# A change to a kernel

A Trainium2 kernel in raw Bass. Each change is traced through the code before it is run; then its result is given, and at the end why.

## The inputs

From the reference program:

~~~python
D_MODEL = 1024
BATCH = 1
SEQ = 256
DEPTH = 2
GDN_HEADS = 8
GDN_DK = 128
GDN_DV = 128
GDN_QK = GDN_HEADS * GDN_DK
GDN_WIDTH = GDN_HEADS * GDN_DV
GDN_CONV_CH = 2 * GDN_QK + GDN_WIDTH
CONV_WIDTH = 5
CHUNK = 64
DIFF_HEADS = 8
DIFF_DH = 64
DIFF_DV = 2 * DIFF_DH
DIFF_QK = DIFF_HEADS * 2 * DIFF_DH
DIFF_WIDTH = DIFF_HEADS * DIFF_DV
Q_BLOCK = 128
ROPE_THETA = 500000.0
ROPE_DIM = DIFF_DH // 4
EPS = 1e-6
_SEG = (GDN_QK, GDN_QK, GDN_WIDTH, 4 * GDN_HEADS, GDN_WIDTH,
        DIFF_QK, DIFF_QK, DIFF_WIDTH, DIFF_WIDTH, D_MODEL, D_MODEL)
N_IN = sum(_SEG)
SPLIT_IDX = tuple(sum(_SEG[:i + 1]) for i in range(len(_SEG) - 1))
DEPTH_2 = 1
MIX_WIDTH = D_MODEL
POOL_WIDTH = MIX_WIDTH // 2
POOL_WINDOWS = (2, 4, 8, 16)
N_POOL_GROUPS = len(POOL_WINDOWS)
POOL_GROUP_DIM = POOL_WIDTH // N_POOL_GROUPS
ATTN_WIDTH = MIX_WIDTH - POOL_WIDTH
HEAD_DIM = 64
N_ATTN_HEADS = ATTN_WIDTH // HEAD_DIM
DILATED_BRANCHES = ((128, 1), (512, 4), (2048, 16))
ATTN_BLOCK = 128
def setup_inputs(seed=0):
    out = dict(first_inputs(seed))
    for name, value in second_inputs(seed + 1).items():
        if name != "x":
            out[name + "_2"] = value
    return out
def setup_inputs(seed=0):
    import zlib
    import numpy as np
    out = dict(_drawn_inputs(seed))
    spreads = {}
    factors = {'diff_subln_w': 3.834,
     'b_router_2': 2.678,
     'b_gate_up_2': 8.0,
     'b_down_2': 8.0,
     'g_ple_2': 7.592}
    for name, (base, spread) in spreads.items():
        noise = np.random.default_rng([zlib.crc32(name.encode()), seed]).standard_normal(out[name].shape)
        drawn = base * np.exp(spread * noise) if base else spread * noise
        out[name] = __import__('jax').numpy.asarray(drawn.astype(out[name].dtype))
    for name, factor in factors.items():
        out[name] = (out[name] * factor).astype(out[name].dtype)
    return out
~~~

## The kernel

This version passes the check below. Parts that the changes do not touch are left out, as marked.

~~~python
import math
from contextlib import ExitStack
import numpy as np
import concourse.bass as bass
from concourse import mybir
F32 = mybir.dt.float32
I32 = mybir.dt.int32
ALU = mybir.AluOpType
ACT = mybir.ActivationFunctionType
AXX = mybir.AxisListType.X
P = 128
S = 256
NT = S // P
D = 1024
KC = D // P
DEPTH = 2
H = 8
PAIRS = 4
NB = 512
# ... lines 20 to 27 left out
GATES = Z_B + D
BASE = 16
LOW, TOP = 4, 3
EPS = 1e-6
NE = 32
# ... lines 33 to 39 stand in the diff
NEG = -1e30
DIFF_SCALE = 64 ** -0.5
C_ID, C_TRI, C_STRICT, C_IOTA, C_LVL = 0, 128, 384, 512, 640
# ... lines 43 to 46 left out
C_N = C_MISC + 12
V_NORM, V_MIX, V_FFN, V_PLE, V_FIN, V_POOL, V_N = 0, 16, 24, 32, 40, 48, 52
GRAM_UNITS = (1, 3, 4, 6)
# ... lines 50 to 55 stand in the diff
    c = np.zeros((P, C_N), np.float32)
    c[:, C_ID:C_ID + P] = j == i
# ... lines 58 to 77 left out
    band = np.zeros((S, 4, S), np.float32)
    for g, w in enumerate((2, 4, 8, 16)):
        for t in range(S):
            band[max(0, t - w + 1):t + 1, g, t] = np.float32(1.0) / np.float32(min(t + 1, w))
            band[t, g, t] -= 1.0
    q = np.arange(S)[:, None]
# ... lines 84 to 89 stand in the diff
        if dist < 0 or (dist > 128 and dist % 4):
            oh[32, m] = NEG
# ... lines 92 to 98 stand in the diff
        def sb(name, shape, dt=F32):
            return ctx.enter_context(nc.sbuf_tensor(name, shape, dt))
        sems = {}
        def s(name):
            if name not in sems:
# ... lines 104 to 111 stand in the diff
            return next(s(name) for name, signals in ONCE.items() if signal in signals)
        def await_once(eng, signal):
            for name, signals in ONCE.items():
                if signal in signals:
                    eng.wait_ge(s(name), signals.index(signal) + 1)
        class Steps:
# ... lines 118 to 121 left out
            def do(self, ins):
                self.n += 1
                ins.then_inc(self.sem, 1)
            def fence(self, but=0):
                self.eng.wait_ge(self.sem, self.base + self.n - but)
            def link(self, ins):
                self.do(ins)
                self.fence()
            def ended(self, n):
                assert self.n == n, (self.n, n)
        ds = bass.ds
# ... lines 133 to 140 left out
        ring = sb("ring", [P, RING * KC * NB])
        x = sb("x", [P, NT, D])
        hT = sb("hT", [P, KC, S])
        c_main = sb("c_main_sb", [P, C_N])
        ident = c_main[:, C_ID:C_ID + P]
        tri = c_main[:, C_TRI:C_TRI + 2 * P].rearrange("p (d j) -> p d j", d=2)
        strict = c_main[:, C_STRICT:C_STRICT + P]
        iota = c_main[:, C_IOTA:C_IOTA + P]
# ... lines 149 to 155 left out
        ones = sb("ones", [P, P])
        vec = sb("vec", [P, V_N])
        conv_wT = sb("conv_wT", [P, DEPTH * TAPS * CB])
        small = sb("small", [P, 64])
        eps, one1, ss, rstd = small[:, 0:1], small[:, 1:2], small[:, 4:6], small[:, 6:8]
# ... lines 161 to 176 left out
        rounds_i = sb("rounds_i", [P, 1], I32)
# ... lines 178 to 182 left out
        def view(at, n):
            return region[:, at:at + n]
# ... lines 185 to 191 left out
        ybT = view(2 * NT * D, KC * S).rearrange("p (k t) -> p k t", k=KC)
        mT = view(6144, KC * S).rearrange("p (k t) -> p k t", k=KC)
        W0 = 12384
        def wk(n, k=1):
            return view(W0 + int(n * NB), int(k * NB))
# ... lines 197 to 203 stand in the diff
        def qkv_unit(u):
            return conv_b[:, 2 * u:2 * u + 2, PAD:PAD + S]
# ... lines 206 to 230 left out
        T, V = units(T_f), units(V_f)
# ... lines 232 to 235 left out
        qs, oh = qsoh[:, 0:2, :], qsoh[:, 2:4, :]
# ... lines 237 to 243 left out
        band = view(6144, 2048).rearrange("p (t g c) -> p t g c", t=NT, g=4)
        mixT = view(8192, 2048).rearrange("p (k t) -> p k t", k=KC)
        pooledT = view(10240, 1024)
        count = view(11264, 512)
        wpool = view(11776, 512).rearrange("p (g c) -> p g c", g=4)
        bout = view(12288, 1024)
        bias2 = view(13312, 4096)
        qkT2 = view(17920, 512)
# ... lines 252 to 260 stand in the diff
        actT = view(6656, 512).rearrange("p (c h t) -> p c h t", c=4, h=2)
        CT, Pg = view(7168, 256).rearrange("p (t c) -> p t c", t=NT), view(7424, 256).rearrange("p (t c) -> p t c", t=NT)
        P1 = view(7680, 128).rearrange("p (t c) -> p t c", t=NT)
        wr = view(7872, 256).rearrange("p (k e) -> p k e", k=KC)
        def te(at):
            return view(at, NT * NE).rearrange("p (t e) -> p t e", t=NT)
        logits, m_gt, m_eq, msk, gates, pre0, pre1, ranks = (te(8128 + 64 * n) for n in range(8))
        top8 = view(8640, 16).rearrange("p (t e) -> p t e", t=NT)
        rt = view(8656, 16)
        gatesT = view(8672, 256)
# ... lines 271 to 283 stand in the diff
        LAYER_TILES, seen = [], [0] * SLOTS
        for pos in range(26):
            slot = pos % LAYER_SLOTS
            LAYER_TILES.append((slot, seen[slot]))
# ... lines 288 to 294 stand in the diff
            elif pos < 12:
                c = Q_B + (pos - 6) * NB
# ... lines 297 to 316 left out
        lay = "(k p) n -> p k n"
        @block.sync
        def _(sp):
            def load(dst, src, name, **kw):
                sp.dma_start(dst, src, **kw).then_inc(s(name), 16)
# ... lines 322 to 327 left out
            def gain_rows():
                for row, name in ((V_MIX, "g_mix_2"), (V_FFN, "g_ffn_2"), (V_PLE, "g_ple_2"), (V_FIN, "final_norm_w")):
                    src = a[name] if name != "final_norm_w" else a[name].rearrange("(l n) -> l n", l=1)
# ... lines 331 to 335 left out
            read = {}
            def load_tile(dst, src, slot, reader):
                if slot in read:
                    sp.wait_ge(s(read[slot][0]), read[slot][1])
                load(dst, src, f"w_in_slot{slot}")
                read[slot] = reader
            for l in range(DEPTH):
                for pos in range(26):
                    slot = LAYER_TILES[pos][0]
# ... lines 345 to 353 left out
                    if pos == 5:
                        sp.wait_ge(s("gpT_sb"), l + 1)
                        load(rows_scratch, gpT, "rows_stored")
                        sp.wait_ge(s("rows_stored"), 16 * (l + 1))
# ... lines 358 to 360 left out
                    if l == 0 and pos == 6:
                        sp.wait_ge(s("bias_rows"), H)
# ... lines 363 to 365 left out
            sp.wait_ge(s("z_gated"), 8 * DEPTH)
# ... lines 367 to 374 left out
            sp.wait_ge(s("x_added"), 4 * DEPTH)
            load(band, a["c_band"].rearrange("(t p) (g c) -> p t g c", p=P, g=4), "mix_in")
            load(count.rearrange("p (t c) -> p t c", t=NT), a["c_count"].rearrange("(t p) c -> p t c", p=P), "mix_in")
            load(wpool, a["w_pool_2"][0].rearrange("g p c -> p g c"), "mix_in")
            sp.wait_ge(s("bias_stored"), 32)
            sp.wait_ge(s("x_final"), NT)
# ... lines 381 to 438 stand in the diff
                    for kp in range(4):
                        for kk in range(2):
# ... lines 441 to 446 stand in the diff
                for k in range(n_k):
                    mm = pe.matmul(dst, lhs(k), w(k), start=(k == 0), stop=(k == n_k - 1))
                return mm
            def blk(ap):
                return lambda t, k: ap[:, t, k * P:(k + 1) * P]
            await_once(pe, "ones_set")
            pe.wait_ge(s("vec_in"), 16 * 2)
            pe.transpose(pb[0][:, 0:V_MIX], wk(0)[0:V_MIX, 0:P], ident[0:V_MIX, 0:V_MIX]).then_inc(once("vec_ps"), 1)
# ... lines 455 to 458 left out
            last.then_inc(once("taps_ps"), 1)
            for l in range(DEPTH):
# ... lines 461 to 467 left out
                if l == 0:
                    await_once(pe, "taps_sb")
# ... lines 470 to 709 left out
            def z2_part(i, parts):
                t, slot = i % 2, MIX_SLOTS[i // 2]
# ... lines 712 to 780 left out
            def mix_out(u, parts):
                t, g = divmod(u, 2)
                slot = MIX_SLOTS[4 + g]
                if parts[0] == 0:
                    await_once(pe, "pmixed")
                    if t == 0:
                        pe.wait_ge(s(f"w_in_slot{slot}"), 16 * LOADED[slot])
# ... lines 788 to 831 left out
            turned_out(3)
            mix_out(3, range(4, 7))
# ... lines 834 to 858 stand in the diff
                        mm = pe.matmul(pb[3][hf * 64:(hf + 1) * 64, :], P1[:, t, :], h2[:, t, hf * NB:(hf + 1) * NB],
                                       start=(t == 0), stop=(t == 1))
                mm.then_inc(s("gather_ps"), 1)
            def turn_gathered():
                for c in range(4):
                    mm = pe.transpose(pb[3][:, c * P:(c + 1) * P], Xs4[:, c // 2, c % 2, :], ident)
                mm.then_inc(s("XT_ps"), 1)
            def combine():
                for hf in range(2):
                    for t in range(NT):
# ... lines 869 to 903 stand in the diff
                mm.then_inc(s("CT_ps"), 1)
                pe.wait_ge(s("act"), i + 1)
                for c in range(4):
                    mm = pe.transpose(pb[0][:, c * P:(c + 1) * P], gm4[:, c, :], ident)
                mm.then_inc(s("actT_ps"), 1)
                pe.wait_ge(s("X_sb"), i + 2)
                turn_gathered()
# ... lines 911 to 941 stand in the diff
            in_layer = Steps(act, "act_layer_steps")
            in_head = Steps(act, "act_head_steps")
            in_merge = Steps(act, "act_merge_steps")
            def copies16(n, scale, bank=0):
                for j, kp in enumerate((0, 2)):
                    act.wait_ge(s("tr_ps"), 4 * n + kp + 1)
                    for kk in range(2):
                        k = 2 * kp + kk
                        dst, sc = scale(k)
                        last = act.activation(dst, pb[bank + kp][:, kk * S:(kk + 1) * S], ACT.Copy, scale=sc)
                    last.then_inc(s("tr_act"), 1)
# ... lines 953 to 959 left out
            def ss_rstd(steps):
                steps.link(act.activation(rstd, ss, ACT.Ln, bias=eps, scale=1.0 / D))
                act.activation(rstd, rstd, ACT.Exp, scale=-0.5).then_inc(s("rstd"), 1)
            def hT_with(at):
                return lambda k: (hT[:, k, :], vec[:, at(k)])
            for l in range(DEPTH):
                for off, n, src in ((R_ALOG, 16, a["a_log"][l:l + 1].rearrange("o d h -> o (d h)")),
# ... lines 967 to 969 left out
                    act.dma_start(rows[:, l * R_N + off:l * R_N + off + n], src.broadcast_to([P, n])).then_inc(s("rows_in"), 16)
            act.dma_start(c_main[:, C_MISC:C_N], a["c_main"][:, C_MISC:C_N]).then_inc(s("rows_in"), 16)
            act.dma_start(pos_i[:, :], a["positions"][0].rearrange("(t p) -> p t", p=P), allow_slow_non_contiguous=True).then_inc(s("rows_in"), 16)
            act.preload_act_table_set("natural_log_exp_and_others")
            await_once(act, "vec_ps")
            act.activation(vec[:, 0:V_MIX], pb[0][:, 0:V_MIX], ACT.Copy).then_inc(once("vec_sb"), 1)
            await_once(act, "taps_ps")
            act.activation(conv_wT[:, 0:TAPS * CB], pb[1][:, 0:TAPS * CB], ACT.Copy)
            act.activation(conv_wT[:, TAPS * CB:2 * TAPS * CB], pb[1][:, P:P + TAPS * CB], ACT.Copy).then_inc(once("taps_sb"), 1)
            await_once(act, "vec_sb")
# ... lines 980 to 984 left out
            await_once(act, "ones_set")
            for l in range(DEPTH):
# ... lines 987 to 1053 left out
                for u in range(12):
                    act.wait_ge(s("seg_ps"), l * 12 + u + 1)
                    dst = (qb, kb, vb)[u // 4]
                    act.activation(dst[:, u % 2, (u // 2 % 2) * NB:(u // 2 % 2 + 1) * NB], pb[u % 4][:, :], ACT.Copy,
                                   scale=rstd[:, u % 2:u % 2 + 1]).then_inc(s("seg_sb"), 1)
# ... lines 1059 to 1187 left out
            def pair_qk(i):
# ... lines 1189 to 1191 left out
                act.activation(qkT2, pb[4][:, :], ACT.Copy).then_inc(s("at_qkT"), 1)
# ... lines 1193 to 1205 left out
            def pair_oT(i):
                act.wait_ge(s("at_qkT_ps"), DEPTH * H + PAIRS + i + 1)
                act.activation(mixT[:, 4 + i, :], pb[4][:, 0:S], ACT.Copy).then_inc(s("at_qkT"), 1)
# ... lines 1209 to 1217 left out
            await_once(act, "pool_ps")
            act.activation(pooledT[:, 0:NB], pb[2][:, :], ACT.Copy)
            act.activation(pooledT[:, NB:2 * NB], pb[3][:, :], ACT.Copy).then_inc(once("pooled"), 1)
            await_once(act, "pmix_ps")
            for g in range(4):
                last = act.activation(mixT[:, g, :], pb[2 + g // 2][:, (g % 2) * S:(g % 2 + 1) * S], ACT.Copy,
                                      scale=vec[:, V_POOL + g:V_POOL + g + 1])
            last.then_inc(once("pmixed"), 1)
# ... lines 1226 to 1235 left out
            copies16(9, lambda k: (hT[:, k, :], vec[:, V_FFN + k:V_FFN + k + 1]))
            row_rstd(me, h2, "x_mixed")
            await_once(act, "top_neg")
# ... lines 1239 to 1246 stand in the diff
            def turned(n):
                act.wait_ge(s("XT_ps"), n)
# ... lines 1249 to 1280 stand in the diff
        @block.vector
        def _(dve):
            me = Steps(dve, "dve_steps")
# ... lines 1284 to 1288 left out
            def copies16(n, scale, bank=0):
                for kp in (1, 3):
                    dve.wait_ge(s("tr_ps"), 4 * n + kp + 1)
                    for kk in range(2):
                        dst, sc = scale(2 * kp + kk)
                        src = pb[bank + kp][:, kk * S:(kk + 1) * S]
                        last = dve.tensor_copy(dst, src) if sc is None else dve.tensor_scalar(dst, src, sc, None, ALU.mult)
                    last.then_inc(s("tr_dve"), 1)
            def normed(dst, n, row, signal):
                dve.wait_ge(s("rstd"), n)
                for t in range(NT):
                    dve.scalar_tensor_tensor(dst[:, t, :], x[:, t, :], rstd[:, t:t + 1], row, ALU.mult, ALU.mult).then_inc(s(signal), 1)
# ... lines 1301 to 1305 left out
            dve.tensor_scalar(ones[:, 0:1], ones[:, 0:1], 1.0, None, ALU.mult).then_inc(once("ones_set"), 1)
            await_once(dve, "ones_set")
            await_once(dve, "vec_sb")
            def angle_rows():
# ... lines 1310 to 1325 left out
                dve.tensor_scalar(sinb[:, :, :], sinb[:, :, :], 1.0, None, ALU.mult).then_inc(once("angles"), 1)
# ... lines 1327 to 1343 left out
            for l in range(DEPTH):
# ... lines 1345 to 1374 left out
                def conv_unit(u):
# ... lines 1376 to 1378 left out
                    for j in range(TAPS):
                        for m in range(2):
                            b = 2 * u + m
                            src, dst = conv_b[:, b, j:j + S], conv_o[u % 2][:, m * S:(m + 1) * S]
# ... lines 1383 to 1671 left out
                for u in range(4):
                    dve.wait_ge(s("xo_ps"), 4 * l + u + 1)
                    xs = x[:, u // 2, (u % 2) * NB:(u % 2 + 1) * NB]
# ... lines 1675 to 1727 left out
            for u in range(4):
                dve.wait_ge(s("xm_ps"), u + 1)
                xs = x[:, u // 2, (u % 2) * NB:(u % 2 + 1) * NB]
                dve.tensor_tensor(xs, xs, pb[MIX_BANKS[u]][:, :], ALU.add).then_inc(s("x_mixed"), 1)
            dve.wait_ge(s("x_mixed"), 4)
# ... lines 1733 to 1739 stand in the diff
            for t in range(NT):
                r2.do(dve.scalar_tensor_tensor(logits[:, t, :], pb[0][:, t * NE:(t + 1) * NE], rstd[:, t:t + 1], brow, ALU.mult, ALU.add))
            r2.fence()
# ... lines 1743 to 1745 left out
            dve.tensor_scalar(rt[:, 0:2].unsqueeze(2), top8[:, :, 0:1], -1.0, None, ALU.mult).then_inc(once("top_neg"), 1)
# ... lines 1747 to 1752 left out
            src, dst = m_eq, pre0
            for sh in (1, 2, 4, 8, 16):
                r2.do(dve.tensor_copy(dst[:, :, 0:sh], src[:, :, 0:sh]))
                r2.link(dve.tensor_tensor(dst[:, :, sh:NE], src[:, :, sh:NE], src[:, :, 0:NE - sh], ALU.add))
                src, dst = dst, (pre1 if dst is pre0 else pre0)
            for t in range(NT):
# ... lines 1759 to 1788 stand in the diff
            n_items = dve.snap(rounds * NE)
            NX = (ROUNDS + 1) * NE
            with dve.Fori(0, n_items) as i:
                in_moe.start(i * 2)
                dve.wait_ge(s("gather_ps"), i + 1)
                for t in range(NT):
                    ins = dve.tensor_scalar(Pg[:, t, :], iota, rkx_f[:, ds(i + t * NX, 1)], gx_f[:, ds(i + t * NX, 1)], ALU.is_equal, ALU.mult)
                ins.then_inc(s("onehot_g"), 1)
# ... lines 1797 to 1841 stand in the diff
        @block.gpsimd
        def _(pool):
            for l in range(DEPTH):
                hb = l * H
                pool.wait_ge(s("b_rows_in"), 16 * (l + 1))
                for n in range(H):
                    E4 = E_all[:, n].rearrange("p (d t) c -> p d t c", d=2)
                    pool.wait_ge(s("gd_ex"), hb + n + 1)
                    pool.tensor_tensor(E4, E4, tri.unsqueeze(2).broadcast_to([P, 2, NT, P]), ALU.mult).then_inc(s("gd_em"), 1)
# ... lines 1851 to 1853 left out
                for n in range(H):
                    pool.wait_ge(s("gd_kkd"), hb + n + 1)
                    for q in range(TOP):
                        if hb + n > 0:
                            pool.wait_ge(s("gd_v_ps"), (hb + n - 1) * TOP + q + 1)
                        pool.tensor_tensor(Lv[q].rearrange("p (d t) c -> p d t c", d=2),
                                           LT_all[:, n].rearrange("p (d t) c -> p d t c", d=2),
                                           lvl[:, q].unsqueeze(2).broadcast_to([P, 2, NT, P]), ALU.mult).then_inc(s("gd_lvl"), 1)
# ... lines 1862 to 1878 left out
~~~

## The check

Each version is built for the chip and then run in the instruction-level simulator with its race detector on. The run must end, and the outputs must be finite and agree with the reference within bounds. A version can fail by a data race, a semaphore race, a deadlock, NaN or inf, wrong values, a read of memory that it has not written, or a refusal by the build. The simulator fills memory that was never written with NaN and refuses most reads of bytes that still belong to an earlier tile.

## Change 1, to the kernel above

~~~diff
--- before.py
+++ after.py
@@ -33,7 +33,9 @@
 TOPK = 4
 CAP = 64
 ROUNDS = S // CAP
-SLOTS = 6
+SLOTS = 8
+SEQ = (4, 3, 2, 1, 6, 7, 0, 5)
+GROUP = 4
 RING = 5
 LAYER_SLOTS = 3
 ROPE_HALF = 8
@@ -50,6 +52,8 @@
 V_BANK = (0, 0, 1)
 GATE_BANKS = ((4, 6), (5, 7))
 MIX_BANKS = (2, 3, 5, 6)
+PLE_BANKS = (0, 1, 3, 2)
+PLE_UNITS = ((0, 0, 0, 512), (0, 1, 0, 512), (1, 0, 0, 512), (1, 1, 0, 256), (1, 1, 256, 256))
 def shape_constants():
     j = np.arange(P)[:, None]
     i = np.arange(P)[None, :]
@@ -84,6 +88,8 @@
     k = np.arange(S)[None, :]
     d = q - k
     count = ((d >= 0) & (d <= 128)).astype(np.float32) + ((d >= 0) & (d % 4 == 0)) + ((d >= 0) & (d % 16 == 0))
+    one_of = np.zeros((P, (ROUNDS + 1) * NE), np.float32)
+    one_of[np.arange(P)[:, None] % NE == np.arange((ROUNDS + 1) * NE)[None, :] % NE] = 1.0
     oh = np.zeros((33, 512), np.float32)
     for m in range(512):
         dist = 255 - m
@@ -92,7 +98,7 @@
             continue
         b = dist if dist < 16 else min(31, 16 + int(math.log(dist / 16) / math.log(2048 / 16) * 16))
         oh[b, m] = 1.0
-    return {"c_main": c, "c_band": band.reshape(S, 4 * S), "c_count": count.astype(np.float32), "c_bucket": oh}
+    return {"c_main": c, "c_band": band.reshape(S, 4 * S), "c_count": count.astype(np.float32), "c_bucket": oh, "c_one_of": one_of}
 def block_kernel(nc, a, out):
     ctx = ExitStack()
     with ctx:
@@ -104,8 +110,8 @@
                 sems[name] = ctx.enter_context(nc.semaphore(name))
             return sems[name]
         ONCE = {
-            "pe_once": ("vec_ps", "taps_ps", "gain_ps", "pool_ps", "pmix_ps", "logits_ps", "rank_ps", "gatesT_ps", "pT_ps"),
-            "act_once": ("vec_sb", "taps_sb", "lam_exp", "sincos", "gain_sb", "pooled", "pmixed", "gate_exp", "gatesT", "pT_sb"),
+            "pe_once": ("vec_ps", "taps_ps", "gain_ps", "pool_ps", "pmix_ps", "logits_ps", "rank_ps", "count_ps", "pT_ps", "gatesT_ps"),
+            "act_once": ("vec_sb", "taps_sb", "lam_exp", "sincos", "gain_sb", "pooled", "pmixed", "gate_exp", "pT_sb", "gatesT"),
             "dve_once": ("ones_set", "lam_sums", "angles", "mix_gain", "top_neg", "mask_sb", "gates_sb"),
         }
         def once(signal):
@@ -197,7 +203,7 @@
         def units(ap):
             return ap.rearrange("p (u c) -> p u c", c=P)
         def slot_mem(slot):
-            return ring[:, slot * KC * NB:(slot + 1) * KC * NB] if slot < RING else view(19552, KC * NB)
+            return ring[:, slot * KC * NB:(slot + 1) * KC * NB] if slot < RING else view((19552, 11360, 15456)[slot - RING], KC * NB)
         def slot_w(slot):
             return slot_mem(slot).rearrange("p (k n) -> p k n", k=KC)
         LT_all, E_all = (slot_mem(3 + n).rearrange("p (h u c) -> p h u c", h=H, u=4) for n in range(2))
@@ -252,9 +258,11 @@
         aT2 = units(view(18432, 1024))
         p2 = [view(4096 + n * 1024, 1024) for n in range(2)]
         h2 = view(0, 2048).rearrange("p (t c) -> p t c", t=NT)
-        bpad = view(2048, 1024)
+        ptok = view(2048, 512).rearrange("p (t c) -> p t c", t=NT)
+        pT = view(2560, 512).rearrange("p (k t) -> p k t", k=2)
         Xs = view(3072, 512)
         Xs4 = Xs.rearrange("p (q m k) -> p q k m", q=2, k=2)
+        one_of, chosen = view(3584, (ROUNDS + 1) * NE), view(3744, CAP)
         XT = view(4096, 512).rearrange("p (c h t) -> p c h t", c=4, h=2)
         gm, uc, sg, ysb = (view(4608 + n * NB, NB) for n in range(4))
         gm4 = gm.rearrange("p (m k) -> p k m", k=4)
@@ -271,13 +279,12 @@
         rkx = view(8928, 320).rearrange("p (t e) -> p t e", t=NT)
         gx = view(9248, 320).rearrange("p (t e) -> p t e", t=NT)
         rkx_f, gx_f = view(8928, 320), view(9248, 320)
-        brow = view(9568, 32)
-        b_down = view(9600, 1024)
+        brow = view(7808, 32)
+        biases = view(9600, 1024)
         grow = view(6144, 1024)
-        ptok = view(11648, 512).rearrange("p (t c) -> p t c", t=NT)
-        pT = view(12160, 512).rearrange("p (k t) -> p k t", k=2)
-        pl = [view(12672 + n * NB, NB) for n in range(4)]
-        xn3 = view(14720, 2048).rearrange("p (t c) -> p t c", t=NT)
+        pl = [view(3072 + n * NB, NB) for n in range(4)]
+        xn3 = view(0, 2048).rearrange("p (t c) -> p t c", t=NT)
+        grow_g = view(5120, 1024)
         grow_l = view(16768, 1024)
         pb = [ctx.enter_context(nc.psum_tensor(f"bank{n}", [P, NB], F32)) for n in range(8)]
         block = ctx.enter_context(nc.Block())
@@ -288,7 +295,7 @@
             seen[slot] += 1
         PER_LAYER = seen
         MIX_SLOTS = (4, 3, 2, 1, 0, 5)
-        LOADED = [DEPTH * n + 1 for n in PER_LAYER]
+        LOADED = [DEPTH * n + (k < 6) for k, n in enumerate(PER_LAYER)]
         def tile_src(l, pos):
             if pos < 6:
                 c = pos * NB
@@ -381,58 +388,62 @@
             for t in range(NT):
                 src = bass.AP(scratch.tensor, 255 - t * P, [[NB - 1, P], [P * NB, H], [1, S]])
                 load(bias2.rearrange("p (h t k) -> p h t k", h=H, t=NT)[:, :, t, :], src, "mix_in")
-            def bias_rows_in(row):
-                for g in range(2):
-                    load(bpad[32 * g:32 * g + 1, :], row[:, g * D:(g + 1) * D], "bias_in")
-            def expert(e, i, slots=range(6)):
-                for j in slots:
-                    if i is None and j in read:
-                        sp.wait_ge(s(read[j][0]), read[j][1])
-                    if j < 4:
-                        src = gate_up_src[ds(e * D + j * 256, 256), :].rearrange("(p k) n -> p (k n)", k=2)
-                    else:
-                        src = down_src[ds(e * D + (j - 4) * 512, 512), :].rearrange("(p k) n -> p (k n)", k=4)
-                    if i is not None:
-                        sp.wait_ge(s({3: "gate_up_ps", 5: "y_ps"}.get(j, f"w_used{j}")), i)
-                    load(slot_mem(j), src, f"w_in_slot{j}")
-                    if i is not None and j == 3:
-                        bias_rows_in(bgu[ds(e, 1), :])
             gate_up_src = a["w_gate_up_2"][0].rearrange("e d n -> (e d) n")
             down_src = a["w_down_2"][0].rearrange("e d n -> (e d) n")
-            bgu = a["b_gate_up_2"][0]
-            expert(0, None, (1, 2, 3, 4))
+            def expert_tile(T, e):
+                j, slot = T % 6, SEQ[T % 8]
+                if j < 4:
+                    src = gate_up_src[ds(e * D + j * 256, 256), :].rearrange("(p k) n -> p (k n)", k=2)
+                else:
+                    src = down_src[ds(e * D + (j - 4) * 512, 512), :].rearrange("(p k) n -> p (k n)", k=4)
+                load(slot_mem(slot), src, f"w_in_slot{slot}")
+            for T in range(4):
+                sp.wait_ge(s(read[SEQ[T]][0]), read[SEQ[T]][1])
+                expert_tile(T, 0)
             await_once(sp, "pooled")
+            load(wr, a["w_router_2"][0].rearrange("(k p) e -> p k e", p=P), "ffn_in")
+            load(brow, a["b_router_2"].broadcast_to([P, NE]), "ffn_in")
             load(grow, a["g_ffn_2"].broadcast_to([P, D]), "g_ffn_in")
             sp.wait_ge(s("x_mixed"), 4)
-            load(wr, a["w_router_2"][0].rearrange("(k p) e -> p k e", p=P), "ffn_in")
-            load(brow, a["b_router_2"].broadcast_to([P, NE]), "ffn_in")
-            load(b_down[0:NE, :], a["b_down_2"][0], "ffn_in")
-            expert(0, None, (0, 5))
+            expert_tile(4, 0)
+            load(biases[0:NE, :], a["b_down_2"][0], "bias_in")
+            for g in range(2):
+                load(biases[NE * (g + 1):NE * (g + 2), :], a["b_gate_up_2"][0, :, g * D:(g + 1) * D], "bias_in")
+            load(one_of, a["c_one_of"], "bias_in")
+            for T in range(5, 8):
+                expert_tile(T, T // 6)
             load(ptok, a["p_2"][0, 0].rearrange("(t p) c -> p t c", p=P), "ple_in")
-            load(grow_l, a["g_final_2"].rearrange("(o n) -> o n", o=1).broadcast_to([P, D]), "ple_in")
-            bias_rows_in(bgu[0:1, :])
+            for T in range(8, 6 * GROUP):
+                sp.wait_ge(s("tile_used"), T + 1)
+                expert_tile(T, T // 6)
             sp.wait_ge(s("rounds_known"), 1)
             rounds = sp.value_load(rounds_i[0:1, 0:1], min_val=1, max_val=ROUNDS)
+            n_groups = sp.snap(rounds * (NE // GROUP))
+            with sp.Fori(1, n_groups) as r:
+                e = sp.snap(r % (NE // GROUP))
+                for T in range(6 * GROUP):
+                    sp.wait_ge(s("tile_used"), r * (6 * GROUP) + (T + 1))
+                    expert_tile(T, e * GROUP + T // 6)
             n_items = sp.snap(rounds * NE)
-            with sp.Fori(1, n_items) as i:
-                e = sp.snap(i % NE)
-                expert(e, i)
+            sp.wait_ge(s("tile_used"), n_items * 6 + 1)
+            load(slot_mem(SEQ[0])[:, 0:2048].rearrange("p (k n) -> p k n", k=2), a["w_ple_proj_2"][0].rearrange(lay, p=P), f"w_in_slot{SEQ[0]}")
             for n in range(2):
-                sp.wait_ge(s(f"w_used{n}"), n_items)
-                load(slot_w(n), a["w_ple_gate_2"][0, :, n * NB:(n + 1) * NB].rearrange(lay, p=P), f"w_in_slot{n}")
-            sp.wait_ge(s("w_used2"), n_items)
-            load(slot_mem(2)[:, 0:2048].rearrange("p (k n) -> p k n", k=2), a["w_ple_proj_2"][0].rearrange(lay, p=P), "w_in_slot2")
-            for t in range(NT):
-                sp.wait_ge(s("y_final"), t + 1)
-                load(out[0][t * P:(t + 1) * P, :], x[:, t, :], "stored")
-            sp.wait_ge(s("stored"), 16 * NT)
+                sp.wait_ge(s("tile_used"), n_items * 6 + (2 + n))
+                load(slot_w(SEQ[1 + n]), a["w_ple_gate_2"][0, :, n * NB:(n + 1) * NB].rearrange(lay, p=P), f"w_in_slot{SEQ[1 + n]}")
+            sp.wait_ge(s("y_sb"), n_items)
+            load(grow_g, a["g_final_2"].rearrange("(o n) -> o n", o=1).broadcast_to([P, D]), "ple_in")
+            for u in range(4):
+                t, g = divmod(u, 2)
+                sp.wait_ge(s("y_final"), u + 1)
+                load(out[0][t * P:(t + 1) * P, g * NB:(g + 1) * NB], x[:, t, g * NB:(g + 1) * NB], "stored")
+            sp.wait_ge(s("stored"), 16 * 4)
         @block.tensor
         def _(pe):
             def w_wait(l, pos):
                 slot, k = LAYER_TILES[pos]
                 pe.wait_ge(s(f"w_in_slot{slot}"), 16 * (l * PER_LAYER[slot] + k + 1))
                 return slot_w(slot)
-            def transpose16(src, n, ready=None, bank=0):
+            def transpose16(src, n, ready=None, bank=0, between=None):
                 for t in range(NT):
                     if ready:
                         pe.wait_ge(s(ready[0]), ready[1] + t * ready[2])
@@ -441,6 +452,8 @@
                             last = pe.transpose(pb[bank + kp][:, (2 * kk + t) * P:(2 * kk + t + 1) * P], src(t, 2 * kp + kk), ident)
                         if t == NT - 1:
                             last.then_inc(s("tr_ps"), 1)
+                if between:
+                    between()
                 pe.wait_ge(s("tr_act"), 2 * (n + 1))
                 pe.wait_ge(s("tr_dve"), 2 * (n + 1))
             def product(dst, lhs, w, n_k=KC):
@@ -834,25 +847,16 @@
             for u in range(4):
                 mix_out(u, range(7, 8))
             transpose16(blk(x), 9, ("x_mixed", 2, 2))
-            pe.wait_ge(s("ffn_in"), 16 * 3)
+            pe.wait_ge(s("ffn_in"), 16 * 2)
             for t in range(NT):
                 mm = product(pb[0][:, t * NE:(t + 1) * NE], lambda k: hT[:, k, t * P:(t + 1) * P], lambda k: wr[:, k, :])
             mm.then_inc(once("logits_ps"), 1)
             await_once(pe, "mask_sb")
-            pe.matmul(pb[1][:, 0:NE], strict, msk[:, 0, :], start=True, stop=True)
+            pe.matmul(pb[1][:, 0:NE], strict, msk[:, 0, :], start=True, stop=True).then_inc(s("tile_used"), len(SEQ))
             pe.matmul(pb[1][:, NE:2 * NE], strict, msk[:, 1, :], start=True, stop=False)
-            pe.matmul(pb[1][:, NE:2 * NE], ones[:, :], msk[:, 0, :], start=False, stop=True)
-            pe.matmul(pb[1][:, 2 * NE:3 * NE], ones[:, :], msk[:, 0, :], start=True, stop=False)
-            pe.matmul(pb[1][:, 2 * NE:3 * NE], ones[:, :], msk[:, 1, :], start=False, stop=True).then_inc(once("rank_ps"), 1)
-            await_once(pe, "gates_sb")
-            for t in range(NT):
-                mm = pe.transpose(pb[2][0:NE, t * P:(t + 1) * P], gates[:, t, :], ident)
-            mm.then_inc(once("gatesT_ps"), 1)
-            await_once(pe, "gatesT")
-            for t in range(NT):
-                for g in range(2):
-                    pe.matmul(pb[4 + 2 * t + g][:, :], gatesT[0:NE, t * P:(t + 1) * P], b_down[0:NE, g * NB:(g + 1) * NB],
-                              start=True, stop=False, skip_group_check=True)
+            pe.matmul(pb[1][:, NE:2 * NE], ones[:, :], msk[:, 0, :], start=False, stop=True).then_inc(once("rank_ps"), 1)
+            pe.matmul(pb[7][:, 0:NE], ones[:, :], msk[:, 0, :], start=True, stop=False)
+            pe.matmul(pb[7][:, 0:NE], ones[:, :], msk[:, 1, :], start=False, stop=True).then_inc(once("count_ps"), 1)
             def gather():
                 for t in range(NT):
                     for hf in range(2):
@@ -869,35 +873,49 @@
                         mm = pe.matmul(pb[4 + 2 * t + hf][:, :], CT[hf * 64:(hf + 1) * 64, t, :], ysb[hf * 64:(hf + 1) * 64, :],
                                        start=False, stop=False, skip_group_check=True)
                 mm.then_inc(s("combined"), 1)
-            pe.wait_ge(s("onehot"), 1)
-            pe.wait_ge(s("h2_sb"), NT)
-            gather()
-            pe.wait_ge(s("X_sb"), 1)
-            turn_gathered()
-            pe.wait_ge(s("rounds_known"), 1)
-            rounds = pe.value_load(rounds_i[0:1, 0:1], min_val=1, max_val=ROUNDS)
-            n_items = pe.snap(rounds * NE)
-            with pe.Fori(0, n_items) as i:
+            def down_biases():
+                await_once(pe, "gates_sb")
+                await_once(pe, "pT_sb")
+                pe.wait_ge(s("rounds_known"), 1)
+                for t in range(NT):
+                    mm = pe.transpose(pb[2][0:NE, t * P:(t + 1) * P], gates[:, t, :], ident)
+                mm.then_inc(once("gatesT_ps"), 1)
+                await_once(pe, "gatesT")
+                for t in range(NT):
+                    for g in range(2):
+                        pe.matmul(pb[4 + 2 * t + g][:, :], gatesT[0:NE, t * P:(t + 1) * P], biases[0:NE, g * NB:(g + 1) * NB],
+                                  start=True, stop=False, skip_group_check=True)
+            def expert(r, q):
+                i = r * GROUP + q
+                first = isinstance(r, int) and i == 0
+                def weights(j):
+                    T = 6 * q + j
+                    slot = SEQ[T % 8]
+                    pe.wait_ge(s(f"w_in_slot{slot}"), 16 * (LOADED[slot] + 1 + T // 8 + r * (6 * GROUP // 8)))
+                    return slot_mem(slot)
                 pe.wait_ge(s("XT_sb"), i + 1)
-                pe.wait_ge(s("y_sb"), i + 1)
-                pe.wait_ge(s("bias_in"), 32 * (i + 1))
+                pe.wait_ge(s("chosen"), i + 1)
                 for hf in range(2):
                     for g in range(2):
-                        pe.matmul(pb[g][hf * 64:(hf + 1) * 64, :], ones[32 * g:32 * g + 1, 0:64],
-                                  bpad[32 * g:32 * g + 1, hf * NB:(hf + 1) * NB], start=True, stop=False)
+                        rows_of = slice(NE * (g + 1), NE * (g + 2))
+                        pe.matmul(pb[g][hf * 64:(hf + 1) * 64, :], chosen[rows_of, :], biases[rows_of, hf * NB:(hf + 1) * NB],
+                                  start=True, stop=False)
                 for j in range(4):
-                    pe.wait_ge(s(f"w_in_slot{j}"), 16 * (LOADED[j] + 1 + i))
-                    wj = slot_mem(j).rearrange("p (k n) -> p k n", k=2)
+                    wj = weights(j).rearrange("p (k n) -> p k n", k=2)
                     for kk in range(2):
                         for g in range(2):
                             for hf in range(2):
                                 c = g * D + hf * NB
                                 mm = pe.matmul(pb[g][hf * 64:(hf + 1) * 64, :], XT[:, 2 * (j % 2) + kk, j // 2, :], wj[:, kk, c:c + NB],
                                                start=False, stop=(j == 3 and kk == 1))
-                    mm.then_inc(s("gate_up_ps" if j == 3 else f"w_used{j}"), 1)
+                    mm.then_inc(s("tile_used"), 1)
                 pe.wait_ge(s("onehot"), i + 2)
                 gather()
-                combine()
+                if first:
+                    down_biases()
+                else:
+                    pe.wait_ge(s("y_sb"), i)
+                    combine()
                 pe.wait_ge(s("onehot_g"), i + 1)
                 for t in range(NT):
                     mm = pe.transpose(pb[2][:, t * P:(t + 1) * P], Pg[:, t, :], ident)
@@ -911,31 +929,53 @@
                 pe.wait_ge(s("CT_sb"), i + 1)
                 pe.wait_ge(s("actT_sb"), i + 1)
                 for j in range(2):
-                    pe.wait_ge(s(f"w_in_slot{4 + j}"), 16 * (LOADED[4 + j] + 1 + i))
-                    wj = slot_mem(4 + j).rearrange("p (k n) -> p k n", k=4)
+                    wj = weights(4 + j).rearrange("p (k n) -> p k n", k=4)
                     for c in range(4):
                         for hf in range(2):
                             mm = pe.matmul(pb[2][hf * 64:(hf + 1) * 64, :], actT[:, c, j, :], wj[:, c, hf * NB:(hf + 1) * NB],
                                            start=(j == 0 and c == 0), stop=(j == 1 and c == 3))
-                    mm.then_inc(s("y_ps" if j == 1 else "w_used4"), 1)
-            pe.wait_ge(s("y_sb"), n_items + 1)
-            combine()
-            pe.wait_ge(s("ple_in"), 16 * 2)
+                    mm.then_inc(s("tile_used"), 1)
+            pe.wait_ge(s("onehot"), 1)
+            pe.wait_ge(s("h2_sb"), NT)
+            gather()
+            pe.wait_ge(s("ple_in"), 16)
             for t in range(NT):
                 for k in range(2):
-                    mm = pe.transpose(pb[3][:, k * S + t * P:k * S + (t + 1) * P], ptok[:, t, k * P:(k + 1) * P], ident)
+                    mm = pe.transpose(pb[2][:, k * S + t * P:k * S + (t + 1) * P], ptok[:, t, k * P:(k + 1) * P], ident)
             mm.then_inc(once("pT_ps"), 1)
-            await_once(pe, "pT_sb")
-            transpose16(blk(x), 10, ("x_moe", 2, 2))
-            pe.wait_ge(s("w_in_slot2"), 16 * (LOADED[2] + 1 + n_items))
-            wp = slot_mem(2)[:, 0:2048].rearrange("p (k n) -> p k n", k=2)
-            for t in range(NT):
-                for g in range(2):
-                    if t == 0:
-                        pe.wait_ge(s(f"w_in_slot{g}"), 16 * (LOADED[g] + 1 + n_items))
-                    product(pb[2 * g + t][:, :], lambda k: hT[:, k, t * P:(t + 1) * P], lambda k: slot_w(g)[:, k, :]).then_inc(s("ple_ps"), 1)
-                    product(pb[4 + 2 * g + t][:, :], lambda k: pT[:, k, t * P:(t + 1) * P],
-                            lambda k: wp[:, k, g * NB:(g + 1) * NB], 2).then_inc(s("ple_ps"), 1)
+            pe.wait_ge(s("X_sb"), 1)
+            turn_gathered()
+            for q in range(GROUP):
+                expert(0, q)
+            rounds = pe.value_load(rounds_i[0:1, 0:1], min_val=1, max_val=ROUNDS)
+            n_groups = pe.snap(rounds * (NE // GROUP))
+            with pe.Fori(1, n_groups) as r:
+                for q in range(GROUP):
+                    expert(r, q)
+            n_items = pe.snap(rounds * NE)
+            per_slot = pe.snap(rounds * (6 * NE // 8))
+            def ple_weights(n):
+                pe.wait_ge(s(f"w_in_slot{SEQ[n]}"), 16 * (LOADED[SEQ[n]] + 1 + per_slot))
+            wp = slot_mem(SEQ[0])[:, 0:2048].rearrange("p (k n) -> p k n", k=2)
+            def ple_rows(u):
+                t, g = divmod(u, 2)
+                product(pb[PLE_BANKS[u]][:, :], lambda k: pT[:, k, t * P:(t + 1) * P],
+                        lambda k: wp[:, k, g * NB:(g + 1) * NB], 2).then_inc(s("ple_ps"), 1)
+            ple_weights(0)
+            ple_rows(0)
+            pe.wait_ge(s("y_sb"), n_items)
+            combine()
+            ple_rows(1)
+            ple_rows(2)
+            pe.wait_ge(s("x_moe"), 4)
+            transpose16(blk(x), 10, None, 4, lambda: ple_rows(3))
+            for u, (t, g, c, n) in enumerate(PLE_UNITS):
+                if u < 2:
+                    ple_weights(1 + g)
+                if u >= 4:
+                    pe.wait_ge(s("ple_low"), u - 3)
+                product(pb[4 + u % 4][:, 0:n], lambda k: hT[:, k, t * P:(t + 1) * P],
+                        lambda k: slot_w(SEQ[1 + g])[:, k, c:c + n]).then_inc(s("ple_ps"), 1)
         @block.scalar
         def _(act):
             me = Steps(act, "act_steps")
@@ -1239,8 +1279,6 @@
             for t in range(NT):
                 last = act.activation(gates[:, t, :], logits[:, t, :], ACT.Exp, bias=rt[:, t:t + 1])
             last.then_inc(once("gate_exp"), 1)
-            await_once(act, "gatesT_ps")
-            act.activation(gatesT[0:NE, :], pb[2][0:NE, 0:2 * P], ACT.Copy).then_inc(once("gatesT"), 1)
             def gathered(n):
                 act.wait_ge(s("gather_ps"), n)
                 act.activation(Xs, pb[3][:, :], ACT.Copy).then_inc(s("X_sb"), 1)
@@ -1249,32 +1287,43 @@
                 act.activation(XT, pb[3][:, :].rearrange("p (c h t) -> p c h t", c=4, h=2), ACT.Copy).then_inc(s("XT_sb"), 1)
             act.preload_act_table_set("sigmoid_and_others")
             gathered(1)
+            await_once(act, "pT_ps")
+            act.activation(pT, pb[2][:, :].rearrange("p (k t) -> p k t", k=2), ACT.Copy).then_inc(once("pT_sb"), 1)
             turned(1)
+            def sigmoids(i):
+                act.wait_ge(s("g_clamped"), i + 1)
+                act.activation(sg, gm, ACT.Sigmoid, scale=1.702).then_inc(s("sig"), 1)
+            def results(i):
+                act.wait_ge(s("tile_used"), i * 6 + (8 + 6))
+                act.activation(ysb, pb[2][:, :], ACT.Copy).then_inc(s("y_sb"), 1)
+            sigmoids(0)
+            gathered(2)
+            await_once(act, "gatesT_ps")
+            act.activation(gatesT[0:NE, :], pb[2][0:NE, 0:2 * P], ACT.Copy).then_inc(once("gatesT"), 1)
+            turned(2)
+            results(0)
             act.wait_ge(s("rounds_known"), 1)
             rounds = act.value_load(rounds_i[0:1, 0:1], min_val=1, max_val=ROUNDS)
             n_items = act.snap(rounds * NE)
-            with act.Fori(0, n_items) as i:
-                act.wait_ge(s("g_clamped"), i + 1)
-                act.activation(sg, gm, ACT.Sigmoid, scale=1.702).then_inc(s("sig"), 1)
+            with act.Fori(1, n_items) as i:
+                sigmoids(i)
                 gathered(i + 2)
                 turned(i + 2)
-                act.wait_ge(s("y_ps"), i + 1)
-                act.activation(ysb, pb[2][:, :], ACT.Copy).then_inc(s("y_sb"), 1)
+                results(i)
             act.preload_act_table_set("natural_log_exp_and_others")
-            await_once(act, "pT_ps")
-            act.activation(pT, pb[3][:, :].rearrange("p (k t) -> p k t", k=2), ACT.Copy).then_inc(once("pT_sb"), 1)
-            copies16(10, lambda k: (hT[:, k, :], vec[:, V_PLE + k:V_PLE + k + 1]))
+            copies16(10, lambda k: (hT[:, k, :], vec[:, V_PLE + k:V_PLE + k + 1]), 4)
             row_rstd(me, xn3, "x_moe")
             def last_rstd(t):
-                act.wait_ge(s("x_ple"), 2 * (t + 1))
+                act.wait_ge(s("x_ple"), (2, 5)[t])
                 me.link(act.activation(xn3[:, t, :], x[:, t, :], ACT.Square, accum_out=ss[:, t:t + 1]))
                 me.link(act.activation(rstd[:, t:t + 1], ss[:, t:t + 1], ACT.Ln, bias=eps, scale=1.0 / D))
                 act.activation(rstd[:, t:t + 1], rstd[:, t:t + 1], ACT.Exp, scale=-0.5).then_inc(s("rstd"), 1)
-            for u in range(4):
+            for u, (t, g, c, n) in enumerate(PLE_UNITS):
+                p_u = pl[2 * t + g][:, c:c + n]
                 act.wait_ge(s("ple_low"), u + 1)
-                me.link(act.activation(pl[u], pl[u], ACT.Exp, scale=-1.0))
-                me.link(act.activation(pl[u], pl[u], ACT.Ln, bias=one1))
-                act.activation(pl[u], pl[u], ACT.Exp, scale=-1.0).then_inc(s("ple_exp"), 1)
+                me.link(act.activation(p_u, p_u, ACT.Exp, scale=-1.0))
+                me.link(act.activation(p_u, p_u, ACT.Ln, bias=one1))
+                act.activation(p_u, p_u, ACT.Exp, scale=-1.0).then_inc(s("ple_exp"), 1)
                 if u == 2:
                     last_rstd(0)
             last_rstd(1)
@@ -1733,7 +1782,8 @@
             dve.wait_ge(s("g_ffn_in"), 16)
             copies16(9, lambda k: (hT[:, k, :], vec[:, V_FFN + k:V_FFN + k + 1]))
             dve.memset(CT, 0.0)
-            dve.wait_ge(s("ffn_in"), 16 * 3)
+            normed(h2, DEPTH + 2, grow, "h2_sb")
+            dve.wait_ge(s("ffn_in"), 16 * 2)
             r2 = Steps(dve, "dve_router_steps")
             await_once(dve, "logits_ps")
             dve.wait_ge(s("rstd"), DEPTH + 2)
@@ -1759,30 +1809,33 @@
                 r2.do(dve.scalar_tensor_tensor(msk[:, t, :], src[:, t, :], rt[:, 4 + t:5 + t], m_eq[:, t, :], ALU.is_le, ALU.mult))
             r2.fence()
             dve.tensor_tensor(msk, msk, m_gt, ALU.add).then_inc(once("mask_sb"), 1)
-            normed(h2, DEPTH + 2, grow, "h2_sb")
-            dve.wait_ge(s("h2_sb"), NT)
-            dve.memset(ysb, 0.0).then_inc(s("y_sb"), 1)
             await_once(dve, "mask_sb")
             await_once(dve, "gate_exp")
             r2.link(dve.tensor_tensor(gates, gates, msk, ALU.mult))
             r2.link(dve.tensor_reduce(rt[:, 6:8], gates, AXX, ALU.add))
             r2.link(dve.reciprocal(rt[:, 8:10], rt[:, 6:8]))
+            await_once(dve, "rank_ps")
+            r2.link(dve.scalar_tensor_tensor(ranks, pb[1][:, 0:2 * NE].rearrange("p (t e) -> p t e", t=NT), 1.0, msk, ALU.add, ALU.mult))
+            r2.link(dve.tensor_scalar(rkx[:, :, 0:NE], ranks, -1.0, None, ALU.add))
+            for t in range(NT):
+                ins = dve.tensor_scalar(P1[:, t, :], iota[:, 0:CAP], rkx[:, t, 0:1], None, ALU.is_equal)
+            ins.then_inc(s("onehot"), 1)
             for t in range(NT):
                 ins = dve.tensor_scalar(gates[:, t, :], gates[:, t, :], rt[:, 8 + t:9 + t], None, ALU.mult)
             ins.then_inc(once("gates_sb"), 1)
-            await_once(dve, "rank_ps")
-            r2.link(dve.scalar_tensor_tensor(ranks, pb[1][:, 0:2 * NE].rearrange("p (t e) -> p t e", t=NT), 1.0, msk, ALU.add, ALU.mult))
+            dve.wait_ge(s("bias_in"), 16 * 4)
+            dve.tensor_scalar(chosen, ones[:, 0:CAP], one_of[:, 0:1], None, ALU.mult).then_inc(s("chosen"), 1)
             await_once(dve, "gates_sb")
             for r in range(ROUNDS + 1):
-                r2.do(dve.tensor_scalar(rkx[:, :, r * NE:(r + 1) * NE], ranks, -1.0 - CAP * r, None, ALU.add))
+                if r > 0:
+                    r2.do(dve.tensor_scalar(rkx[:, :, r * NE:(r + 1) * NE], ranks, -1.0 - CAP * r, None, ALU.add))
                 r2.do(dve.tensor_copy(gx[:, :, r * NE:(r + 1) * NE], gates))
-            r2.link(dve.tensor_reduce(rt[:, 10:11], pb[1][:, 2 * NE:3 * NE], AXX, ALU.max))
+            r2.fence()
+            await_once(dve, "count_ps")
+            r2.link(dve.tensor_reduce(rt[:, 10:11], pb[7][:, 0:NE], AXX, ALU.max))
             r2.link(dve.tensor_scalar(rt[:, 11:12], rt[:, 10:11], float(CAP), 1.0, ALU.is_gt, ALU.add))
             for r in range(2, ROUNDS):
                 r2.link(dve.scalar_tensor_tensor(rt[:, 11:12], rt[:, 10:11], float(CAP * r), rt[:, 11:12], ALU.is_gt, ALU.add))
-            for t in range(NT):
-                ins = dve.tensor_scalar(P1[:, t, :], iota[:, 0:CAP], rkx[:, t, 0:1], None, ALU.is_equal)
-            ins.then_inc(s("onehot"), 1)
             dve.tensor_copy(rounds_i[:, :], rt[:, 11:12]).then_inc(s("rounds_known"), 1)
             dve.wait_ge(s("rounds_known"), 1)
             rounds = dve.value_load(rounds_i[0:1, 0:1], min_val=1, max_val=ROUNDS)
@@ -1797,45 +1850,46 @@
                 for t in range(NT):
                     ins = dve.tensor_scalar(P1[:, t, :], iota[:, 0:CAP], rkx_f[:, ds(i + (t * NX + 1), 1)], None, ALU.is_equal)
                 ins.then_inc(s("onehot"), 1)
-                dve.wait_ge(s("gate_up_ps"), i + 1)
+                dve.wait_ge(s("tile_used"), i * 6 + (8 + 4))
                 dve.tensor_scalar(gm, pb[0][:, :], 7.0, None, ALU.min).then_inc(s("g_clamped"), 1)
                 in_moe.link(dve.tensor_scalar(uc, pb[1][:, :], 7.0, -7.0, ALU.min, ALU.max))
                 dve.wait_ge(s("g_clamped"), i + 1)
                 in_moe.link(dve.scalar_tensor_tensor(uc, uc, 1.0, gm, ALU.add, ALU.mult))
                 dve.wait_ge(s("sig"), i + 1)
                 dve.tensor_tensor(gm, uc, sg, ALU.mult).then_inc(s("act"), 1)
+                dve.tensor_scalar(chosen, ones[:, 0:CAP], one_of[:, ds(i + 1, 1)], None, ALU.mult).then_inc(s("chosen"), 1)
                 dve.wait_ge(s("CT_ps"), i + 1)
                 dve.tensor_copy(CT, pb[2][:, 0:2 * P].rearrange("p (t c) -> p t c", t=NT)).then_inc(s("CT_sb"), 1)
                 dve.wait_ge(s("actT_ps"), i + 1)
                 dve.tensor_copy(actT, pb[0][:, :].rearrange("p (c h t) -> p c h t", c=4, h=2)).then_inc(s("actT_sb"), 1)
                 in_moe.ended(2)
-            dve.wait_ge(s("combined"), n_items + 1)
+            dve.wait_ge(s("combined"), n_items)
             for u in range(4):
                 xs = x[:, u // 2, (u % 2) * NB:(u % 2 + 1) * NB]
                 dve.tensor_tensor(xs, xs, pb[4 + u][:, :], ALU.add).then_inc(s("x_moe"), 1)
             dve.wait_ge(s("x_moe"), 4)
-            copies16(10, lambda k: (hT[:, k, :], vec[:, V_PLE + k:V_PLE + k + 1]))
-            r3 = r2
+            copies16(10, lambda k: (hT[:, k, :], vec[:, V_PLE + k:V_PLE + k + 1]), 4)
             def gate_low(u):
-                dve.wait_ge(s("ple_ps"), 2 * u + 1)
-                t = u // 2
-                dve.tensor_scalar(pl[u], pb[t + 2 * (u % 2)][:, :], rstd[:, t:t + 1], -40.0, ALU.mult, ALU.max).then_inc(s("ple_low"), 1)
+                t, g, c, n = PLE_UNITS[u]
+                dve.wait_ge(s("ple_ps"), 4 + u + 1)
+                dve.tensor_scalar(pl[2 * t + g][:, c:c + n], pb[4 + u % 4][:, 0:n], rstd[:, t:t + 1], -40.0, ALU.mult, ALU.max).then_inc(s("ple_low"), 1)
             def last_norm(t):
-                dve.wait_ge(s("x_ple"), 2 * (t + 1))
+                dve.wait_ge(s("x_ple"), (2, 5)[t])
                 dve.wait_ge(s("rstd"), DEPTH + 4 + t)
-                dve.scalar_tensor_tensor(x[:, t, :], x[:, t, :], rstd[:, t:t + 1], grow_l, ALU.mult, ALU.mult).then_inc(s("y_final"), 1)
+                for g in range(2):
+                    xs = x[:, t, g * NB:(g + 1) * NB]
+                    dve.scalar_tensor_tensor(xs, xs, rstd[:, t:t + 1], grow_g[:, g * NB:(g + 1) * NB], ALU.mult, ALU.mult).then_inc(s("y_final"), 1)
             dve.wait_ge(s("ple_in"), 16 * 2)
             dve.wait_ge(s("rstd"), DEPTH + 3)
             gate_low(0)
-            for u in range(4):
-                t, g = divmod(u, 2)
-                if u < 3:
+            for u, (t, g, c, n) in enumerate(PLE_UNITS):
+                if u + 1 < len(PLE_UNITS):
                     gate_low(u + 1)
+                p_u = pl[2 * t + g][:, c:c + n]
                 dve.wait_ge(s("ple_exp"), u + 1)
-                dve.wait_ge(s("ple_ps"), 2 * u + 2)
-                r3.link(dve.tensor_tensor(pl[u], pl[u], pb[4 + t + 2 * g][:, :], ALU.mult))
-                xs = x[:, t, g * NB:(g + 1) * NB]
-                dve.tensor_tensor(xs, xs, pl[u], ALU.add).then_inc(s("x_ple"), 1)
+                r2.link(dve.tensor_tensor(p_u, p_u, pb[PLE_BANKS[2 * t + g]][:, c:c + n], ALU.mult))
+                xs = x[:, t, g * NB + c:g * NB + c + n]
+                dve.tensor_tensor(xs, xs, p_u, ALU.add).then_inc(s("x_ple"), 1)
                 if u == 2:
                     last_norm(0)
             last_norm(1)
~~~

### Trace

1. The diff in order.
   - Constants: `SLOTS = 8`, `SEQ`, `GROUP = 4`, `PLE_BANKS`, `PLE_UNITS`, and a new input `c_one_of`.
   - `ONCE` gains `count_ps` and swaps the order of pT and gatesT.
   - Slots 6 and 7 become `view(11360)` and `view(15456)`.
   - `ptok`, `pT`, `one_of`, `chosen`, `brow`, `biases`, `pl`, `xn3` and `grow_g` are new or moved.
   - `LOADED` is changed for slots 6 and 7.
   - SP: expert loads become a tile stream gated by `tile_used`; PLE loads and output stores change.
   - PE: rank and count matmuls, `down_biases`, `expert`, and a PLE tail on banks 0 to 7.
   - ACT: item 0 is peeled; `copies16` takes bank 4.
   - DVE: `normed(h2)` comes earlier, `ysb` memset is gone, `chosen` is added, and the tail has five units.

2. Space inside the region.
   - h2/xn3 0–2048, ptok 2048–2560, pT 2560–3072, Xs 3072–3584, one_of 3584–3744, chosen 3744–3808, XT from 4096.
   - P1 7680–7808, brow 7808–7840, wr 7872–8128, gx ends 9568, biases 9600–10624.
   - Slot 6 is 11360–15456, slot 7 15456–19552, slot 5 19552–23648.
   - No live pair overlaps during the expert loop.

3. Are the new slots loaded over live mix data? `expert_tile(4, 0)` (slot 6) covers wpool, bout and part of count and of bias2. T=5 (slot 7) covers aT2. All follow `sp.wait_ge(s("x_mixed"), 4)`, behind all four mix products. Slots 0 and 5 (T=6, 7) lost their `read` wait, but `MIX_SLOTS[4]` and `[5]` are read only by `mix_out`, which the same wait covers. The wr and brow loads now wait only for `pooled`. They lie in band (6144–8192), whose shown use ends at `pool_ps`. Lines 237–243 are left out, so another view there is not visible. T=0..3 index `read[4],[3],[2],[1]`; the mix loads that fill it are also left out.

4. Tile stream counts. PE adds `len(SEQ)` = 8 once, then 1 per tile.
   - SP before T=8 waits for 9 = 8 + tile 0, which is the tile in slot 4. T=23 waits for 24, tile 15 done.
   - r=1, T=0 waits for 25, tile 16 done, and 24 is divisible by 8, so the slot is again 4.
   - DVE item 0 waits for 12, four tiles; ACT waits for 14, six tiles. Item 31 gives 198 and 200, correct.
   - PE's weight wait is `16 * (LOADED[slot] + 1 + T // 8 + r * 3)`. Slot 6, T=4: 16*(0+1)=16, the first load. Slot 4, T=8: one load more. Three loads per slot per group agree.
   - Expert index: `e * GROUP + T // 6`, with e = r % 8, covers 32 experts.
   - One engine increments `tile_used`, so no two producers compete. The step of 8 on a matmul is unusual. The Trainium skill's overview page says compute semaphores step by 1, and the same rule reads as a convention for counts; nothing shown refuses a larger one. This stays a small risk.

5. Bias selection. `one_of[p, c]` is 1 where p%32 equals c%32; `chosen` is ones times column i+1, at most column 128 of 160. Rows 32–64 select gate rows of `biases`, and rows 64–96 up rows, both operands starting at the same partition. Four DMAs raise `bias_in` to 64, and DVE waits for 64 before the first `chosen`. PE waits for `chosen` ≥ i+1, so it inherits the load. DVE rewrites `chosen` after `tile_used` i*6+12, behind the bias matmuls. Closed both ways.

6. First item, can it deadlock?
   - PE: gather, then pT transposes to bank 2 after `ple_in` 16 (only ptok can have raised it, since grow_g waits for the last `y_sb`), X_sb 1, turn.
   - ACT: gathered(1), pT copy, turned(1), sigmoids(0), gathered(2), gatesT, turned(2), results(0).
   - PE in item 0: XT_sb 1, chosen 1, four tiles, onehot 2, gather, `down_biases`. DVE reaches onehot 2 after gather_ps 1, and has sent gates_sb and rounds_known.
   - g_clamped 1 follows tile_used 12, so ACT reaches gatesT. PE then goes on to CT, actT and X_sb 2.
   - Once order: PE sends rank, count, pT, gatesT; ACT sends gate_exp, pT_sb, gatesT. Both match the tuples. No cycle.

7. Banks in the loop.
   - Bank 7 holds the count; `down_biases` starts a group there after rounds_known, behind the count's read.
   - Bank 1 holds ranks; item 0 overwrites it after `chosen` 1, which follows the linked read of ranks.
   - Bank 2: `await_once(pe, "pT_sb")`, then gatesT, then CT_sb, then y_sb i in the next item, each before reuse.
   - Bank 3: XT_sb i+1 precedes the next gather, and X_sb i+2 the turn.
   - Combine of item i-1 reads ysb and CT before the new CT_ps, so DVE's rewrite is ordered. `combined` counts n_items-1 plus the tail, n_items in all.

8. Removed y_sb memset: item 0 no longer combines, and `results(0)` is the first write of ysb. ysb overlies grow; h2_sb NT is waited on by PE before gather, so grow's reads are over. The early `normed` has g_ffn_in 16 and its own rstd wait.

9. Tail loads and weights. SP waits n_items*6+1, +2, +3 for slots 4, 3, 2. PE adds per_slot = rounds*24 loads. All agree. grow_g (5120–6144) overlies uc and sg; the last y_sb follows `act`, so both are dead. pl covers Xs, one_of, chosen, XT and gm. DVE writes it after rstd, which ACT issues after turned(n_items+1), itself behind XT_ps. xn3 over h2 is behind the last gather_ps.

10. Tail banks. ple_rows 0 and 1 use banks 0 and 1, already drained. Row 2 uses bank 3 after y_sb n_items, which ACT sends after turned(n_items+1). Row 3 uses bank 2, also after that y_sb. Transposes go to banks 4–7 after x_moe 4. Unit 4 reuses bank 4 after ple_low 1. `gate_low(u)` waits 4+u+1, matching four row increments. `PLE_BANKS[2 * t + g]` matches the writes.

11. Last norms. x_ple is 2 after t=0 and 5 after t=1. rstd column 0 is rewritten after units 0 and 1 used it. y_final reaches 4, stores are 16*4, and each half row is stored after its own count. The act cycle at u==2 needs only x_ple 2, which DVE produces from ple_exp 1 and 2.

12. Weighing: no fault appears in counts, banks or values. The riskiest new access is the slot 6 and 7 weight load over the mix region, closed by `sp.wait_ge(s("x_mixed"), 4)`. Remaining doubt is the increment of 8 and the omitted views near wr. The forecast is a pass.

Verdict before the run: it passes the check (chance of passing: 82 in 100).

### Result

The version passed the check. It also gave the right result on a Trainium2 chip.

## Why change 1 passed

A near version failed with a data race:

~~~text
PsumBankConflict: PSUM bank conflict (core 0): PE WRITE(bank0) and the earlier DVE READ(bank0) both use PSUM bank 0, partitions 0-31, and nothing orders them: the earlier instruction is DVE instruction #1518 and engine PE is only synchronized with DVE instructions through #1508.
Prior Instruction I-8782 : DVE TensorReduce wait:S[pe_once]>=8 out=[dt.float32@region_set+8666:[[23648, 128], [1, 1]]] in=[dt.float32@bank0_set+64:[[512, 128], [1, 32]]] op=AluOpType.max axis=AxisListType.X  update:S[dve_router_steps]++1
[cut]
~~~

From that version to this one:

~~~diff
--- before.py
+++ after.py
@@ -856,6 +856,6 @@
             pe.matmul(pb[1][:, NE:2 * NE], strict, msk[:, 1, :], start=True, stop=False)
             pe.matmul(pb[1][:, NE:2 * NE], ones[:, :], msk[:, 0, :], start=False, stop=True).then_inc(once("rank_ps"), 1)
-            pe.matmul(pb[0][:, 2 * NE:3 * NE], ones[:, :], msk[:, 0, :], start=True, stop=False)
-            pe.matmul(pb[0][:, 2 * NE:3 * NE], ones[:, :], msk[:, 1, :], start=False, stop=True).then_inc(once("count_ps"), 1)
+            pe.matmul(pb[7][:, 0:NE], ones[:, :], msk[:, 0, :], start=True, stop=False)
+            pe.matmul(pb[7][:, 0:NE], ones[:, :], msk[:, 1, :], start=False, stop=True).then_inc(once("count_ps"), 1)
             def gather():
                 for t in range(NT):
@@ -877,4 +877,5 @@
                 await_once(pe, "gates_sb")
                 await_once(pe, "pT_sb")
+                pe.wait_ge(s("rounds_known"), 1)
                 for t in range(NT):
                     mm = pe.transpose(pb[2][0:NE, t * P:(t + 1) * P], gates[:, t, :], ident)
@@ -947,5 +948,4 @@
             for q in range(GROUP):
                 expert(0, q)
-            pe.wait_ge(s("rounds_known"), 1)
             rounds = pe.value_load(rounds_i[0:1, 0:1], min_val=1, max_val=ROUNDS)
             n_groups = pe.snap(rounds * (NE // GROUP))
@@ -1833,5 +1833,5 @@
             r2.fence()
             await_once(dve, "count_ps")
-            r2.link(dve.tensor_reduce(rt[:, 10:11], pb[0][:, 2 * NE:3 * NE], AXX, ALU.max))
+            r2.link(dve.tensor_reduce(rt[:, 10:11], pb[7][:, 0:NE], AXX, ALU.max))
             r2.link(dve.tensor_scalar(rt[:, 11:12], rt[:, 10:11], float(CAP), 1.0, ALU.is_gt, ALU.add))
             for r in range(2, ROUNDS):
~~~

The passing version could most easily have broken on the count's PSUM bank. PE releases expert item 0 on `pe.wait_ge(s("chosen"), i + 1)`. DVE sends the first `chosen` before it reads the count. Item 0 then writes `pb[0]` and `pb[1]` with the bias matmuls.

The near version put the count in `pb[0][:, 2 * NE:3 * NE]`. After `chosen`, DVE issues 9 instructions for `rkx` and `gx` (one for r = 0, two each for r = 1 to 4). The `tensor_reduce` is the tenth, which fits the message's #1508 and #1518. PE's write to bank 0, likely the item 0 bias matmul, was therefore unordered with that read. The rule comes from the message and from the Trainium skill's PSUM page: two engines must be ordered on one bank and quadrant, whatever columns they touch.

Here the count sits in `pb[7][:, 0:NE]`. The next printed PE write there is in `down_biases`, behind `pe.wait_ge(s("rounds_known"), 1)`. DVE sends `rounds_known` only after the linked reduce. In the near version that wait stood after all of `expert(0, q)`, too late for item 0's writes to bank 0. Bank 7 is also covered by `pe.wait_ge(s("onehot"), i + 2)`, which stands before `down_biases` in item 0: DVE sends the second `onehot` inside its loop, after the linked reduce. Bank 1's rank read is linked before `chosen`.

The trace in hindsight. Step 7 decided it: bank 7 is rewritten "after rounds_known, behind the count's read", and bank 1 after `chosen`, behind the linked rank read. The doubt in step 4 over the `tile_used` increment of 8 is settled: build, simulator and chip run accepted it. Step 3 left open the omitted views near `wr` and the mix loads that fill `read`; the check reported nothing there, though the lines stay unprinted. The last step named the slot 6 and 7 loads as riskiest, while the near run points to the count's bank, which step 7 had closed.

To carry over. When a change releases PE's first loop item on an earlier DVE signal, list every PSUM read DVE issues after that signal, and check that each bank's next PE write waits for a signal sent after the read, even where the columns differ.
